# A change to a kernel

A Trainium2 kernel in Tile. Each change is traced through the code before it is run; then its result is given, and at the end why.

## The inputs

From the reference program:

~~~python
D_MODEL = 2048
BATCH = 1
SEQ = 256
DEPTH = 1
LRU_WIDTH = D_MODEL
LRU_HEADS = 16
LRU_HEAD_DIM = LRU_WIDTH // LRU_HEADS
CONV_W = 4
LRU_C = 8.0
HEAD_DIM = 128
N_Q_HEADS = 16
N_KV_HEADS = 4
GQA_GROUP = N_Q_HEADS // N_KV_HEADS
WINDOW = 128
ATTN_WIDTH = N_Q_HEADS * HEAD_DIM
KV_WIDTH = N_KV_HEADS * HEAD_DIM
N_BRANCHES = 2
C_IN = 2 * LRU_WIDTH + ATTN_WIDTH + 2 * KV_WIDTH + N_BRANCHES * D_MODEL
SPLITS = tuple(np.cumsum([LRU_WIDTH, LRU_WIDTH, ATTN_WIDTH, KV_WIDTH, KV_WIDTH]).tolist())
FFN_HIDDEN = int(math.ceil(8 * D_MODEL / 3 / 256) * 256)
N_MOD = 6
EPS = 1e-6
kernel_name = "hybrid_rglru_swa_sink_adaln_block"
_drawn_inputs = setup_inputs
def setup_inputs(seed: int = 0) -> dict:
    key = jax.random.key(seed)
    ks = jax.random.split(key, 24)
    f32 = jnp.float32
    def nrm(k, shape, scale):
        return jax.random.normal(k, shape, f32) * scale
    a0 = jax.random.uniform(ks[11], (DEPTH, LRU_WIDTH), f32, 0.9, 0.999)
    p0 = a0 ** (1.0 / LRU_C)
    lru_lambda = jnp.log(p0) - jnp.log1p(-p0)
    return {
        "x": nrm(ks[0], (BATCH, SEQ, D_MODEL), 1.0),
        "c": nrm(ks[1], (BATCH, D_MODEL), 1.0),
        "ada_w": nrm(ks[2], (DEPTH, D_MODEL, N_MOD * D_MODEL), D_MODEL ** -0.5),
        "ada_b": nrm(ks[3], (DEPTH, N_MOD * D_MODEL), 0.01),
        "norm1_g": 1.0 + nrm(ks[4], (DEPTH, D_MODEL), 0.02),
        "w_in": nrm(ks[5], (DEPTH, D_MODEL, C_IN), D_MODEL ** -0.5),
        "b_in": nrm(ks[6], (DEPTH, C_IN), 0.01),
        "conv_w": nrm(ks[7], (DEPTH, CONV_W, LRU_WIDTH), CONV_W ** -0.5),
        "conv_b": nrm(ks[8], (DEPTH, LRU_WIDTH), 0.01),
        "lru_wa": nrm(ks[9], (DEPTH, LRU_HEADS, LRU_HEAD_DIM, LRU_HEAD_DIM), LRU_HEAD_DIM ** -0.5),
        "lru_ba": nrm(ks[10], (DEPTH, LRU_WIDTH), 0.01),
        "lru_wx": nrm(ks[12], (DEPTH, LRU_HEADS, LRU_HEAD_DIM, LRU_HEAD_DIM), LRU_HEAD_DIM ** -0.5),
        "lru_bx": nrm(ks[13], (DEPTH, LRU_WIDTH), 0.01),
        "lru_lambda": lru_lambda,
        "sinks": nrm(ks[14], (DEPTH, N_Q_HEADS), 0.5),
        "w_lru_out": nrm(ks[15], (DEPTH, LRU_WIDTH, D_MODEL), LRU_WIDTH ** -0.5),
        "w_attn_out": nrm(ks[16], (DEPTH, ATTN_WIDTH, D_MODEL), ATTN_WIDTH ** -0.5),
        "w_o": nrm(ks[17], (DEPTH, D_MODEL, D_MODEL), D_MODEL ** -0.5),
        "norm2_g": 1.0 + nrm(ks[18], (DEPTH, D_MODEL), 0.02),
        "w_ffn_in": nrm(ks[19], (DEPTH, D_MODEL, 2 * FFN_HIDDEN), D_MODEL ** -0.5),
        "w_ffn_out": nrm(ks[20], (DEPTH, FFN_HIDDEN, D_MODEL), FFN_HIDDEN ** -0.5),
        "final_g": 1.0 + nrm(ks[21], (D_MODEL,), 0.02),
    }
def setup_inputs(seed=0):
    import zlib
    import numpy as np
    out = dict(_drawn_inputs(seed))
    spreads = {}
    factors = {'ada_b': 2.782,
     'norm1_g': 4.259,
     'b_in': 4.816,
     'conv_b': 5.821,
     'lru_ba': 40.35,
     'lru_bx': 27.97,
     'sinks': 7.97,
     'norm2_g': 4.583,
     'final_g': 7.701}
    for name, (base, spread) in spreads.items():
        noise = np.random.default_rng([zlib.crc32(name.encode()), seed]).standard_normal(out[name].shape)
        drawn = base * np.exp(spread * noise) if base else spread * noise
        out[name] = __import__('jax').numpy.asarray(drawn.astype(out[name].dtype))
    for name, factor in factors.items():
        out[name] = (out[name] * factor).astype(out[name].dtype)
    return out
~~~

## The kernel

This version passes the check below. Parts that the changes do not touch are left out, as marked.

~~~python
import math
from contextlib import ExitStack
import concourse.bass as bass
import concourse.tile as tile
from concourse import mybir
from concourse.masks import make_identity
from concourse._compat import with_exitstack
F32 = mybir.dt.float32
F32R = mybir.dt.float32r
AF = mybir.ActivationFunctionType
ALU = mybir.AluOpType
AX = mybir.AxisListType
PSUM = bass.MemoryType.PSUM
P = 128
D = 2048
S = 256
NK = D // P
# ... lines 18 to 22 left out
CH = 1024
# ... lines 24 to 26 left out
V_CB = V_CW + 64
V_BA, V_BX, V_LAM = V_CB + 16, V_CB + 32, V_CB + 48
V_ADA = V_CB + 64
V_SINK = V_ADA + 96
# ... lines 31 to 38 stand in the diff
N_PIECES, N_F, K_FIRST = 3, 4, 2
H_0 = 2.0
H_US = 0.07
AHEAD_T = 2.5
SLACK = (2.0, 2.0, 3.0)
LATE = 1.0
# ... lines 45 to 47 left out
SEVEN = tuple(range(6, 36, 4))
SEVEN_1, SLAB_7 = (4, 6, 10, 12), 1
SLAB_G = 4
# ... lines 51 to 57 stand in the diff
    ctx: ExitStack, tc, vecs, x_t, x_r, ada_k, ada_t, w_in, bv_row, bm_row, lru_w, w_lru, w_att, w_o,
    w_f1, w_f2a, w_f2d, w_f2b, w_f2c, fg_row, out,
):
    nc = tc.nc
# ... lines 62 to 71 stand in the diff
        used["b4"] -= b4
        used["m"] -= m
    def b4(name, dt=F32, shape=(4, S)):
        used["b4"] += 1
        return bp.tile([P, *shape], dt, tag="b4", name=name)
    def h_tiles(name):
        ts = [bp.tile([P, 2, 2, S], F32R, tag="b4", name=f"{name}{i}") for i in range(N_H)]
        return [[ts[kt // 2][:, kt % 2, i, :] for i in range(2)] for kt in range(NK)]
    def sum_bank(name):
        return ps.tile([P, 512], F32, tag="bank", name=name)
    def wtile(name):
        return ps.tile([P, 2, S], F32, tag="bank", name=name)
    def mtile(name):
        used["m"] += 1
# ... lines 86 to 88 left out
    def rows(t):
        return slice(t * P, (t + 1) * P)
    def early_root():
        nc.scalar.activation(sp.tile([P, 1], F32, tag="st", name="early"), eps_t, AF.Sqrt)
    vec = const.tile([P, NV], F32, name="vec")
    nc.sync.dma_start(vec, vecs)
    def load_x(name):
        ts = []
        for q in range(4):
            t = b4(f"{name}{q}")
            nc.sync.dma_start(t, x_t[:, 4 * q:4 * q + 4, :])
            ts.append(t)
        return ts
# ... lines 102 to 111 left out
    def keep_warm(n, of_w=False):
        warm = in_rows_of(wtile("warm")) if of_w else mtile("warm")
        for _ in range(n):
            nc.tensor.matmul(warm[:, 0:P], lhsT=ones, rhs=ones, start=True, stop=True)
        free(m=0 if of_w else 1)
    keep_warm(N_WARM[0])
# ... lines 118 to 126 stand in the diff
            crow_of(i).rearrange("p (j n) -> p j n", n=P), ident.unsqueeze(1).broadcast_to([P, 4, P]),
            cact[:, 4 * i:4 * i + 4].unsqueeze(2).broadcast_to([P, 4, P]), op=ALU.mult,
        )
        c_ps.append(mtile(f"c_ps{i}"))
# ... lines 131 to 140 left out
    def c_rows(a, b):
        for i in range(a, b):
            nc.vector.tensor_copy(crow_of(i), c_ps[i])
            free(m=1)
# ... lines 145 to 159 left out
    clock = {"pe": 0.0, "dve": 0.0, "act": 0.0, "dma": 0.0, "slack": SLACK[0]}
    def charge(dve=0.0, act=0.0):
        clock["dve"] = max(clock["dve"], clock["pe"]) + dve
        clock["act"] = max(clock["act"], clock["pe"]) + act
    def load_time(cols):
        clock["dma"] = max(clock["dma"], clock["pe"]) + cols * T_DMA
        return clock["dma"] + 2
    posts = []
    streams = []
    sides = []
    def run_posts():
        for g in list(posts):
            try:
                charge(*next(g))
            except StopIteration:
                posts.remove(g)
    class Side:
        def __init__(self, gen, most=1):
            self.gen, self.most = gen, most
            self.cost = next(gen)
        def fits(self):
            c = self.cost
            return all(n == 0 or used[k] + n <= room[k] for k, n in zip(("b4", "m"), c[2:4])) and (len(c) < 5 or c[4]())
        def advance(self, force=False):
            if self.cost is None or not (force or self.fits()):
                return False
            charge(*self.cost[:2])
            self.cost = next(self.gen, None)
            return True
        def finish_to(self, there):
            while not there():
                assert self.advance(True)
        def finish(self, meanwhile):
            while self.cost is not None:
                if not self.advance():
                    clock["pe"] += 1
                    meanwhile()
    def run_sides(end):
        for s in sides:
            for _ in range(s.most):
                if s.cost is None:
                    break
                if max(clock["dve"], clock["pe"]) + s.cost[0] > end + clock["slack"]:
# ... lines 203 to 205 left out
                if max(clock["act"], clock["pe"]) + s.cost[1] > end + clock["slack"] or not s.advance():
                    break
    class Item:
        def __init__(self, src, cols, mm, post=None, keep=False, weight=1, used=None, before=()):
            self.src, self.cols, self.mm, self.post, self.keep, self.weight = src, cols, mm, post, keep, weight
            self.used, self.before = slice(*(used or (0, cols))), list(before)
            self.sums = None
    items = []
    live = {}
    at = {"fill": 0, "add": 0, "load": 0, "made": 0, "hi": 0, "lo": 0}
# ... lines 216 to 221 left out
    def do_load(i):
        src, cols = items[i].src, items[i].cols
# ... lines 224 to 226 left out
        raw = wp.tile([P, CH], F32, tag="raw", name=f"raw{i}", bufs=AHEAD - 1)
        cs = items[i].used
        nc.sync.dma_start(raw[:, cs], src)
        live[i] = [raw, None, None, load_time(cs.stop - cs.start)]
# ... lines 231 to 237 left out
    def do_hi(i):
# ... lines 239 to 241 left out
        else:
            hi = wp.tile([P, CH], F32R, tag="hi", name=f"hi{i}", bufs=N_HI)
        nc.scalar.copy(hi[:, cs], live[i][0][:, cs])
        clock["act"] = max(clock["act"], live[i][3])
        charge(0, (cs.stop - cs.start) * T_ACT)
        live[i][1], live[i][3] = hi, clock["act"]
    def do_lo(i):
        cs, keep = items[i].used, items[i].keep
        if keep:
            lo = b4(f"lo{i}", F32R, (CH,))
        else:
            lo = wp.tile([P, CH], F32R, tag="lo", name=f"lo{i}", bufs=N_LO)
        raw, hi = live[i][0], live[i][1]
        nc.vector.tensor_tensor(lo[:, cs], raw[:, cs], f32(hi[:, cs]), op=ALU.subtract)
        clock["dve"] = max(clock["dve"], live[i][3])
        charge((cs.stop - cs.start) * T_DVE, 0)
        live[i][2], live[i][3] = lo, clock["dve"]
    def upto(what, fn, n):
        while at[what] < min(n, len(items)):
            fn(at[what])
            at[what] += 1
    def step(i):
        it = items[i]
        if not items[min(i + N_LO, len(items)) - 1].keep:
            run_posts()
        upto("load", do_load, i + AHEAD)
        upto("made", do_made, i + N_MADE)
        upto("hi", do_hi, i + N_HI)
        upto("lo", do_lo, i + N_LO)
        if items[min(i + N_LO, len(items)) - 1].keep:
# ... lines 272 to 276 left out
        for h in streams:
            h.fetch()
        _, hi, lo, t = live.pop(i)
        clock["pe"] = max(clock["pe"], t)
        end = clock["pe"] + it.cols * T_PE * it.weight
        it.mm(hi, lo)
        run_sides(end)
        clock["pe"] = end
        if it.post is not None:
            posts.append(it.post())
# ... lines 287 to 293 left out
    def add_slab(slab, name, act, k0, k1, post, in_rows=False, before=None, late=0):
        banks = []
        def products(a, b):
            def go(hi, lo):
                if a == k0 + late and before is not None:
                    before()
                if a == k0:
                    banks.extend(wtile(f"{name}_{k0}_{i}") for i in range(2))
# ... lines 302 to 304 left out
                for kt, f in parts:
# ... lines 306 to 308 left out
                    if in_rows:
                        w = (hi[:, c0:c0 + 512], lo[:, c0:c0 + 512])
                        mm3(banks[f].rearrange("p j n -> p (j n)"), (ah[:, rows(f)], al[:, rows(f)]), w, first, last)
# ... lines 312 to 315 left out
        for a in range(k0, k1, 2):
            b = min(a + 2, k1)
            items.append(Item(
# ... lines 319 to 321 left out
    def seven(loads, block, by_k, act, bank, begin, end, post=None):
        got = {}
        where = {(k, n): (k, n * 512) if by_k else (n, k * 512) for k in range(2) for n in range(2)}
        def products(*jobs):
            def go(hi, lo):
                for a, c0, to in jobs:
                    shared = to in "pqru"
                    w = [h[:, c0:c0 + 512] for h in (hi, lo)]
# ... lines 330 to 336 stand in the diff
            for j in range(2):
                nc.gpsimd.dma_start(got["x"][:, j * 512:(j + 1) * 512], block(j, j), accum_op=ALU.add)
        def first(i):
            return got["x"], 0
        def second(i):
# ... lines 342 to 348 stand in the diff
        plain = ((0, (0, 0), "p"), (1, (1, 0), "00"), (6, (1, 1), "01"))
        for l in range(2):
            jobs = [(a, where[kn][1], to) for a, kn, to in plain if where[kn][0] == l]
            cs = [where[kn][1] for _, kn, _ in plain if where[kn][0] == l]
            used = (min(cs), max(cs) + 512)
            items.append(Item(
                loads[l][:, slice(*used)], CH, products(*jobs), weight=0.25 * len(jobs), used=used,
            ))
        items.append(Item(first, CH, products((3, 0, "r"), (5, 512, "u")), weight=0.5))
        items[-1].sums = fill, add
        items.append(Item(second, CH, products((4, 0, "q"), (2, 512, "10")), post, weight=0.5))
    def sums_of(to, a11, a12, a21, a22):
        s1, s2, s3, s4 = (to[:, i, :] for i in range(SUMS))
        nc.vector.tensor_tensor(s1, a21, a22, op=ALU.subtract)
        nc.vector.tensor_tensor(s3, a11, a21, op=ALU.subtract)
# ... lines 364 to 424 stand in the diff
    def x_norm(kt, n):
        x = xT[kt // 4][:, kt % 4:kt % 4 + n, :]
        nc.vector.tensor_tensor(x, x, rx.unsqueeze(1).broadcast_to([P, n, S]), op=ALU.mult)
        normed.update(range(kt, kt + n))
    hx = {}
    def h_f32(kt):
        tj = hx[kt] = sp.tile([P, S], F32, tag="t2", name=f"hx{kt}")
        nc.scalar.activation(
            tj, xT[kt // 4][:, kt % 4, :], AF.Identity, bias=modc[:, 0, kt:kt + 1], scale=modc[:, 1, kt:kt + 1],
# ... lines 434 to 437 left out
    def modulated():
        for kt in range(2):
# ... lines 440 to 448 left out
        for kt in range(2, NK):
# ... lines 450 to 458 left out
        free(b4=4)
# ... lines 460 to 463 left out
    def start_post(i, s, last):
        def post(banks):
# ... lines 466 to 474 left out
            if i == 0 and s == SL_V:
                free(b4=1)
            if not last:
                return
            if s != SL_V:
                for j in range(4):
                    for t in range(2):
                        nc.tensor.transpose(banks[j // 2][:, j % 2, rows(t)], a[:, t, j * P:(j + 1) * P], ident)
                for j in range(4):
                    v = V_BIN + 4 * s + j
                    nc.scalar.activation(acc[s][:, j, :], banks[j // 2][:, j % 2, :], AF.Identity, bias=vec[:, v:v + 1])
                yield 0, 1.7
            ready.add(s)
        return post
    def piece_ready(i):
# ... lines 490 to 496 stand in the diff
    def load_bias():
        bvb.append(b4("bvb", F32, (512,)))
        nc.sync.dma_start(bvb[0], bv_row.partition_broadcast(P))
    class First:
# ... lines 501 to 508 left out
        def products(self, kt, n):
            if kt == 0:
                self.banks.append([
                    wtile(f"w{n}_{i}") if n < 2 else mtile(f"w{n}_{i}").rearrange("p (j n) -> p j n", n=S)
                    for i in range(2)
                ])
            for t in range(2):
                nc.tensor.matmul(
                    in_rows_of(self.banks[n][t]), lhsT=hx[kt][:, rows(t)], rhs=self.w[kt, n],
                    start=kt == 0, stop=kt == K_FIRST - 1, skip_group_check=True,
                )
            if n % 2:
                free(b4=1)
        def post(self, n):
            for _ in start_post(0, self.slabs[n], False)(self.banks[n]):
                pass
            if n > 1:
                free(m=2)
    def cuts():
        ends, t = [[0] * len(START)], 0.0
        for i in range(N_PIECES):
            row = []
            for n, k0 in enumerate(ends[-1]):
                k1 = K_FIRST if i == 0 and n < N_F else k0 + 1
                while not (i == 0 and n < N_F) and k1 < NK and k1 + 1 <= H_0 + H_US * (t + (k1 - k0) * T_PE * 512):
# ... lines 534 to 536 left out
                row.append(k1)
            ends.append(row)
# ... lines 539 to 546 left out
                piece_ready(i) if s == START[0] else load_bias if (i, s) == (0, SL_K) else None,
            )
    gate_d = {m: dp.tile([NK, P], F32, name=f"gate_d{m}") for m in (2, 5)}
    def ada_to(*ms):
# ... lines 551 to 557 stand in the diff
        nc.tensor.transpose(ps[0:NK, 0:P], modc[:, m, :], ident)
        row = sp.tile([P, S], F32, tag="t2", name=f"g{m}_row")
        nc.scalar.copy(row[0:NK, 0:P], ps[0:NK, 0:P])
        free(m=1)
# ... lines 562 to 566 left out
    def decay(_):
        lam = vec[:, V_LAM:V_LAM + NK]
# ... lines 569 to 575 left out
        nc.scalar.activation(z_, z_, AF.Exp, scale=-1.0)
# ... lines 577 to 592 left out
        nc.vector.tensor_scalar(psp, psp, 8.0, None, op0=ALU.mult)
        ready.add("decay")
    y_hi, y_lo = {}, {}
# ... lines 596 to 602 stand in the diff
            yield 1.3, 0
            h = 4 * g + j
            cw = lambda k: vec[:, V_CW + 16 * k + h:V_CW + 16 * k + h + 1]
            nc.vector.tensor_scalar(
                uc[:, j, :], u[:, j, :], cw(3), vec[:, V_CB + h:V_CB + h + 1], op0=ALU.mult, op1=ALU.add
            )
            for k in range(3):
                d = 3 - k
                nc.vector.scalar_tensor_tensor(
                    uc[:, j, d:], u[:, j, :S - d], cw(k), uc[:, j, d:], op0=ALU.mult, op1=ALU.add
                )
        waiting = []
        def sigmoids():
            for ps, dst, i, vb in waiting:
                for j in range(2):
                    h = 4 * g + 2 * i + j
                    nc.scalar.activation(dst[:, 2 * i + j, :], ps[:, j, :], AF.Sigmoid, bias=vec[:, vb + h:vb + h + 1])
            waiting.clear()
            free(m=2)
        for i in range(2):
# ... lines 623 to 625 left out
            for w, dst, vb in ((0, r, V_BA), (1, ig, V_BX)):
                ps = mtile(f"lr{g}{w}{i}").rearrange("p (j n) -> p j n", n=S)
                for j in range(2):
                    nc.tensor.matmul(
                        ps[:, j, :], lhsT=lw[:, w, 2 * i + j, :], rhs=uc[:, 2 * i + j, :],
                        start=j == 0, stop=True, skip_group_check=True,
                    )
                waiting.append((ps, dst, i, vb))
        free(b4=1)
# ... lines 635 to 639 left out
        for j in range(4):
# ... lines 641 to 643 left out
            nc.scalar.activation(a[:, j, :], r[:, j, :], AF.Exp, scale=nsp[:, h:h + 1])
            nc.scalar.activation(r[:, j, :], r[:, j, :], AF.Tanh, scale=psp[:, h:h + 1])
# ... lines 646 to 659 left out
        free(b4=5)
# ... lines 661 to 666 left out
        free(b4=1)
        y_hi[g], y_lo[g] = yh, yl
    masks = []
    def make_mask():
        mask = sp.tile([P, 256], F32, tag="rx", name="mask", bufs=1)
        masks.append(mask)
# ... lines 673 to 681 left out
    at_hi, at_lo = {}, {}
    def attention(g):
# ... lines 684 to 687 left out
        sink = vec[:, V_SINK + 4 * g:V_SINK + 4 * g + 4]
        for blk in range(2):
# ... lines 690 to 694 left out
            for i in range(4 // per):
# ... lines 696 to 701 left out
                pss.append(ps)
            yield 0.6 * (blk + 1), 0
            if blk == 1:
                used["b4"] -= 1
            sc = b4(f"sc{g}{blk}", F32, (4, nkeys))
            free(m=blk + 1)
# ... lines 708 to 723 left out
            for j in range(4):
                nc.scalar.activation(sc[:, j, :], sc[:, j, :], AF.Exp, bias=nm[:, j:j + 1], accum_out=den[:, j:j + 1])
# ... lines 726 to 732 left out
            for kb in range(blk + 1):
# ... lines 734 to 736 left out
                pts.append(pt)
            yield 0, 0.55 * (blk + 1)
            for kb in range(blk + 1):
                pT = sp.tile([P, 512], F32, tag="t2", name=f"pT{g}{blk}{kb}")
                nc.scalar.copy(pT, pts[kb])
                pTs.append(pT)
            free(m=blk + 1)
# ... lines 744 to 748 left out
            dst = slice(blk * P, (blk + 1) * P)
            yield 0, 0.55
            nc.scalar.copy(oh[:, :, dst], pov)
            yield 0.6, 0
            nc.vector.tensor_tensor(ol[:, :, dst], pov, f32(oh[:, :, dst]), op=ALU.subtract)
            free(m=1)
        free(b4=2)
        at_hi[g], at_lo[g] = oh, ol
    def mixers(todo):
        for f, g in todo:
# ... lines 759 to 761 left out
    def load_gate_bias(s):
        def before():
            bias[s] = sp.tile([P, 512], F32, tag="bm", name=f"bm{s}", bufs=1)
            nc.sync.dma_start(bias[s], bm_row[(s - SL_GL) * 512:(s - SL_GL + 1) * 512].partition_broadcast(P))
        return before
    def gate_post(s, i, to):
        def post(banks):
            dst, b = b4(f"gate{s}", F32, (2, 512)), bias.pop(s)
            for t in range(2):
                nc.vector.tensor_tensor(dst[:, t, :], in_rows_of(banks[t]), b, op=ALU.add)
            yield 1.4, 0
            nc.scalar.activation(dst, dst, AF.Sigmoid)
            to[i] = dst
# ... lines 775 to 778 left out
            nc.vector.tensor_tensor(g[:, t, :], in_rows_of(banks[t]), g[:, t, :], op=ALU.mult)
    def lru_post(s):
        def post(banks):
# ... lines 782 to 790 stand in the diff
    def turned(rows_, name):
        pts = [mtile(f"{name}{i}").rearrange("p (j n) -> p j n", n=S) for i in range(2)]
        for j in range(4):
            for t in range(2):
                nc.tensor.transpose(pts[j // 2][:, j % 2, rows(t)], rows_[:, t, j * P:(j + 1) * P], ident)
        return pts
    def parts_of(pts, hi, lo):
# ... lines 798 to 802 left out
        free(m=2)
        yield 1.4, 0
    def att_post(s):
        def post(banks):
# ... lines 807 to 816 left out
            free(b4=2)
# ... lines 818 to 820 left out
    def of(his, los, until=None):
        def act(kt):
            g = kt // 4
            while until is not None and g not in los:
                assert until(g), (used, [x.cost for x in mix])
            while until is None and g not in los:
# ... lines 827 to 832 left out
    aact = of(at_hi, at_lo, lambda g: force(g))
# ... lines 834 to 838 left out
    def first_gate():
        gate_rows(2)
        for h in range(2):
            g1.append(b4(f"g1{h}", F32, (CH,)))
# ... lines 843 to 845 left out
    x1d = dp.tile([S, D], F32, name="x1d")
    xr, x1T, pts = [], {}, {}
    ss2 = const.tile([P, 2, 4], F32, name="ss2")
    def load_rows(s):
        def before():
# ... lines 851 to 857 stand in the diff
    def g1_of(s):
        return g1[s // 2][:, s % 2 * 512:(s % 2 + 1) * 512]
    def o_post(s):
        def post(banks):
# ... lines 862 to 872 left out
            for t in range(2):
                nc.scalar.activation(y[:, t, :], xr[s][:, t, :], AF.Square, accum_out=ss2[:, t, s:s + 1])
            keep_rows(s)
            free(b4=1)
# ... lines 877 to 881 left out
    def hold_sides():
        clock["slack"] = -1e9
        return 0, 0
    items[-2].before.append(hold_sides)
    def turn(p, of_w=False):
        pt = wtile(f"pt{p}") if of_w else mtile(f"pt{p}").rearrange("p (j n) -> p j n", n=S)
        for j in range(2):
            for t in range(2):
                c = (2 * p + j) % 4 * P
                nc.tensor.transpose(pt[:, j, rows(t)], xr[p // 2][:, t, c:c + P], ident)
        pts[p] = (pt, 0 if of_w else 1)
    def turned_copy(p, eng):
        pt, m = pts.pop(p)
        x1T[p] = b4(f"x1T{p}", F32, (2, S))
        eng(x1T[p], pt)
        free(m=m)
    h2, h_sum = {}, {}
    def second_norm(banks):
        sides[:] = [ada]
        clock["slack"] = SLACK[1]
        hh = h2["parts"] = h_tiles("h2_")
# ... lines 903 to 905 left out
        for t in range(2):
            nc.vector.tensor_tensor(y[:, t, :], in_rows_of(banks[t]), g1_of(3), op=ALU.mult)
            nc.vector.tensor_tensor(xr[3][:, t, :], xr[3][:, t, :], y[:, t, :], op=ALU.add)
            nc.scalar.activation(y[:, t, :], xr[3][:, t, :], AF.Square, accum_out=ss2[:, t, 3:4])
# ... lines 910 to 916 left out
        nc.scalar.activation(sr, sr, AF.Sqrt, bias=eps_t, scale=1.0 / D)
# ... lines 918 to 920 left out
        r2, diag = b4("r2")[:, 0, :], y[:, 0, 0:S]
        nc.vector.tensor_scalar(diag[:, rows(0)], ident, sr[:, 0:1], None, op0=ALU.mult)
        nc.scalar.activation(diag[:, rows(1)], ident, AF.Copy, scale=sr[:, 1:2])
# ... lines 924 to 927 left out
        def scaled(p, r):
            if p in pts:
                (pt, m), x1T[p] = pts.pop(p), b4(f"x1T{p}", F32, (2, S))
            else:
                pt, m = x1T[p], 0
            for j in range(2):
                nc.vector.scalar_tensor_tensor(
                    x1T[p][:, j, :], pt[:, j, :], modc[:, 4, 2 * p + j:2 * p + j + 1], r, op0=ALU.mult, op1=ALU.mult
                )
            free(m=m)
        def high(p):
            for j in range(2):
                kt = 2 * p + j
                nc.scalar.activation(hh[kt][0], x1T[p][:, j, :], AF.Identity, bias=modc[:, 3, kt:kt + 1])
        def low(p):
            for j in range(2):
                kt = 2 * p + j
                nc.vector.scalar_tensor_tensor(
                    hh[kt][1], x1T[p][:, j, :], modc[:, 3, kt:kt + 1], f32(hh[kt][0]),
                    op0=ALU.add, op1=ALU.subtract,
                )
        def rest():
# ... lines 950 to 957 left out
            for k in SEVEN_1:
                x = x1T[k // 2]
                for j in range(2):
                    nc.scalar.activation(x[:, j, :], x[:, j, :], AF.Identity, bias=modc[:, 3, k + j:k + j + 1])
                yield 0, 1.0
                hs = sp.tile([P, 512], F32, tag="t2", name=f"hs{k}").rearrange("p (i n) -> p i n", n=P)
                sums_of(hs, x[:, 0, rows(0)], x[:, 1, rows(0)], x[:, 0, rows(1)], x[:, 1, rows(1)])
# ... lines 965 to 980 left out
        posts.append(rest())
    f_hi, f_lo, f_sum, silu = {}, {}, {}, {}
    def h2act(kt):
        return h2["parts"][kt]
# ... lines 985 to 991 left out
    def up_f_post(s):
        def post(banks):
            sg = silu.pop(s)
# ... lines 995 to 998 left out
            pts = turned(sg, f"ft{s}_")
            yield 0, 0
            yield from f_parts(s, pts)
        return post
# ... lines 1003 to 1009 stand in the diff
        plain_ = [j for j in range(2) if j not in seven_]
        if plain_:
# ... lines 1012 to 1018 stand in the diff
        if plain_:
            nc.vector.tensor_tensor(fc[:, 1], pts[plain_[0]], f32(fc[:, 0]), op=ALU.subtract)
            f_hi[s], f_lo[s] = fc[:, 0], fc[:, 1]
        for j in seven_:
            fs = f_sum[4 * s + 2 * j]
            sums_of(fs[:, 3:7, :], fs[:, 0, :], fs[:, 1, :], pts[j][:, 0, P:], fs[:, 2, :])
        free(m=2)
        yield 1.5, 0
    def add_pair(s):
        banks, v = {}, {}
        def bank(to):
            if to not in banks:
                banks[to] = sum_bank(f"f{to}_{s}")
            return banks[to]
        def plain(k, n):
            def go(hi, lo):
                for t in range(2):
                    for kt in (k, k + 1):
                        c0 = (kt - k) * 512
                        a = [h[:, rows(t)] for h in h2act(kt)]
                        mm3(bank(f"{t}{n}"), a, (hi[:, c0:c0 + 512], lo[:, c0:c0 + 512]), kt == 0, kt == NK - 1)
            return go
        def act(k):
            def of_a(a):
                if a > 2:
                    return [h_sum[k][:, h, a - 3, :] for h in range(2)]
                return [h[:, rows(a // 2)] for h in h2act(k + (a > 0))]
# ... lines 1046 to 1052 stand in the diff
            nc.vector.tensor_tensor(x[:, 0, :], banks["q"], g[:, 0, :], op=ALU.add)
            nc.vector.tensor_tensor(g[:, 1, :], banks["u"], x[:, 0, :], op=ALU.add)
            yield 1.3, 0
            nc.vector.tensor_tensor(x[:, 1, :], banks["r"], g[:, 1, :], op=ALU.subtract)
            nc.vector.tensor_tensor(x[:, 0, :], banks["r"], x[:, 0, :], op=ALU.subtract)
            yield 1.3, 0
        def gated_rows():
# ... lines 1060 to 1066 left out
            free(b4=1)
            yield 4.0, 1.4
            yield 0, 0
            pts = turned(x, f"ft{s}_")
            free(b4=1)
            yield 0, 0
            yield from f_parts(s, pts)
        start = len(items)
# ... lines 1075 to 1078 left out
        for k in [next(kinds[c]) for c in turns]:
# ... lines 1080 to 1087 left out
            for n in range(2):
                items.append(Item(loads[n], CH, plain(k, n), gated_rows if (k, n) == (others[-1], 1) else None))
        if s == SLAB_G:
            items[start + 2].before.append(all_modulations)
# ... lines 1092 to 1104 left out
    def x2_of(t, a, b):
        return fin["x2", t, a // CH][:, a % CH:(b - 1) % CH + 1]
    def g2_of(a, b):
        return fin["g2", a // CH][:, a % CH:(b - 1) % CH + 1]
    def fg_of(a, b):
        return fin["fg", a // CH][:, a % CH:(b - 1) % CH + 1]
# ... lines 1111 to 1114 left out
    def fetch(h, *what):
        def stage():
            cs = slice(h * CH, (h + 1) * CH)
            for t in what:
                if t == "fg":
                    x = fin["fg", h] = bp.tile([P, CH], F32, tag="b4", name=f"fg{h}")
                    nc.sync.dma_start(x, fg_row[cs].partition_broadcast(P))
                elif t == "g2":
                    x = fin["g2", h] = bp.tile([P, CH], F32, tag="b4", name=f"g2{h}")
                    nc.sync.dma_start(x, gate_half(5, h))
                else:
                    x = fin["x2", t, h] = bp.tile([P, CH], F32, tag="b4", name=f"x2{t}{h}")
                    nc.sync.dma_start(x, x1d[rows(t), cs])
            return 0, 0
        return stage
    def out_products(jobs, t2=(0, 1), hold=None, after=None):
        def go(hi, lo):
            if hold is not None:
# ... lines 1133 to 1148 left out
    def seven_last(k, n, src):
# ... lines 1150 to 1158 left out
        def own(to):
# ... lines 1160 to 1193 left out
        free(b4=2)
# ... lines 1195 to 1197 left out
    def add_block(t, ps, c0, cols, dst=None):
# ... lines 1199 to 1201 left out
        dst = x2 if dst is None else dst
        nc.vector.tensor_tensor(dst, y, x2, op=ALU.add)
# ... lines 1204 to 1207 left out
        nc.scalar.activation(y, x2, AF.Square, accum_out=fin["ss"][:, t, n:n + 1])
# ... lines 1209 to 1227 left out
    for n, src in ((0, w_f2a), (2, w_f2d)):
        start = len(items)
        kinds = {"7": iter(SEVEN), "-": iter(k for k in range(0, EARLY, 2) if k not in SEVEN)}
        turns = [next(kinds[c]) for c in TURNS]
        for k in turns + list(range(EARLY, NH if n == 0 else EARLY, 2)):
# ... lines 1233 to 1235 left out
            for kt in (k, k + 1):
                items.append(Item(
                    src[kt], CH, out_products([(kt, n, 0), (kt, n + 1, 512)]), blocks(0, 2) if kt == NH - 1 else None,
                ))
        end = len(items)
        if n == 0:
            items[end - 12].before.append(fetch(0, "g2", 0, 1))
        else:
            items[start + 8].before.append(fetch(0, "fg"))
            items[end - 14].before.append(fetch(1, "g2", 0, 1))
            items[end - 6].before.append(fetch(1, "fg"))
    for i, k in enumerate(range(EARLY, NH, 2)):
        items.append(Item(
            w_f2b[i], CH, out_products([(k, 2, 0), (k + 1, 2, 512)]), blocks(2, 3) if k == NH - 2 else None,
        ))
    held = []
    def root(t, ss, bias):
        r = sp.tile([P, 1], F32, tag="r3", name=f"r3{t}")
        nc.scalar.activation(r, ss, AF.Sqrt, bias=bias, scale=1.0 / D)
        return r
    def finish_first():
        for _ in residual(0, 3):
# ... lines 1258 to 1262 left out
        o, late = out[rows(0), :], x2_of(0, 1536, D)
        nc.scalar.activation(fin["x2", 0, 0], fin["x2", 0, 0], AF.Copy, scale=r)
        nc.sync.dma_start(o[:, :CH], fin["x2", 0, 0])
        nc.vector.scalar_tensor_tensor(late, late, r, fg_of(1536, D), op0=ALU.mult, op1=ALU.mult)
        nc.vector.tensor_scalar(x2_of(0, CH, 1536), x2_of(0, CH, 1536), r, None, op0=ALU.mult)
        nc.sync.dma_start(o[:, CH:], fin["x2", 0, 1])
# ... lines 1269 to 1272 left out
    def last_rows():
        for i in range(2):
            ps = fin["late", i] = wtile(f"late{i}")[:, 0, :]
            for n, (hi, lo, (kt, _, c0)) in enumerate(held):
                mm3(
                    ps, [a[:, rows(1)] for a in fact(kt)], [w[:, c0 + i * 256:c0 + (i + 1) * 256] for w in (hi, lo)],
                    n == 0, n == len(held) - 1,
                )
    def finish_last():
        ss = fin["ss"][:, 1, :]
        a, b = 1536, 1792
        y, _ = add_block(1, fin["late", 0], a, 256)
        nc.scalar.activation(y, x2_of(1, a, b), AF.Square, accum_out=ss[:, 3:4])
        z = b4("z")[:, 0, :]
        y, _ = add_block(1, fin["late", 1], b, 256, z)
        nc.scalar.activation(y, z, AF.Square, accum_out=ss[:, 4:5])
        pre = sp.tile([P, 1], F32, tag="st", name="st31")
        nc.vector.tensor_reduce(pre, ss[:, 0:4], axis=AX.X, op=ALU.add)
        nc.vector.tensor_scalar(pre, pre, 1.0 / D, EPS, op0=ALU.mult, op1=ALU.add)
        nc.vector.tensor_tensor(x2_of(1, a, b), x2_of(1, a, b), fg_of(a, b), op=ALU.mult)
        nc.vector.tensor_tensor(x2_of(1, b, D), z, fg_of(b, D), op=ALU.mult)
        r = root(1, ss[:, 4:5], pre)
        nc.vector.reciprocal(r, r)
        for i in (0, 2, 3, 1):
            cs = slice(i * 512, (i + 1) * 512)
            x2 = x2_of(1, cs.start, cs.stop)
            if i == 0:
                nc.scalar.activation(x2, x2, AF.Copy, scale=r)
            else:
                nc.vector.tensor_scalar(x2, x2, r, None, op0=ALU.mult)
            if i == 3:
                nc.sync.dma_start(out[rows(1), CH:], fin["x2", 1, 1])
            elif i < 2:
                nc.scalar.dma_start(out[rows(1), cs], x2)
    for i, k in enumerate(range(EARLY, NH, 2)):
        items.append(Item(
            w_f2c[i], CH,
            out_products([(k, 3, 0), (k + 1, 3, 512)], (0,), held, last_rows if k == NH - 2 else None), keep=True, weight=0.5,
        ))
    todo = iter([(decay, 0)] + [(f, g) for f in (lru, attention) for g in range(4)])
# ... lines 1313 to 1329 stand in the diff
    for t in range(2):
        for q in (2, 3):
            nc.tensor.matmul(
                ssc[:, t:t + 1], lhsT=sqx[q][:, 0, rows(t)], rhs=ones[:, 0:1], start=q == 2, stop=q == 3,
# ... lines 1334 to 1336 left out
    nc.scalar.activation(rc, ssc[:, 0:2], AF.Sqrt, bias=eps_t, scale=1.0 / D)
    free(m=1)
    sum_first(NK // 2, NK)
    def until(cols):
        while not cols <= cols_done:
            ada.advance(True)
    ada.advance(True)
    ada.advance(True)
    nc.vector.reciprocal(rc, rc)
    diag = sqx[0][:, 2, :]
    nc.vector.tensor_scalar(diag[:, rows(0)], ident, rc[:, 0:1], None, op0=ALU.mult)
    nc.scalar.activation(diag[:, rows(1)], ident, AF.Copy, scale=rc[:, 1:2])
    rx_ps = mtile("rx_ps")[:, 0:S]
    nc.tensor.matmul(rx_ps, lhsT=ones, rhs=diag, start=True, stop=True)
    keep_warm(N_WARM[2])
    rx = sp.tile([P, S], F32, tag="rx", name="rx", bufs=1)
    nc.scalar.copy(rx, rx_ps)
    dst = modc[:, 1, 0:1]
    nc.vector.tensor_tensor_reduce(
        out=sqx[0][:, 1, 0:P], in0=sc_ps, in1=ident, op0=ALU.mult, op1=ALU.add, scale=1.0,
        scalar=vec[:, V_ADA + NK:V_ADA + NK + 1], accum_out=dst,
    )
    nc.vector.scalar_tensor_tensor(dst, dst, 1.0, vec[:, V_N1:V_N1 + 1], op0=ALU.add, op1=ALU.mult)
# ... lines 1360 to 1362 left out
    nc.vector.scalar_tensor_tensor(x0, x0, dst, rx_ps, op0=ALU.mult, op1=ALU.mult)
    hx[0] = sp.tile([P, S], F32, tag="t2", name="hx0")
    nc.vector.tensor_scalar(hx[0], x0, modc[:, 0, 0:1], None, op0=ALU.add)
    normed.update((0, 1))
    free(b4=6, m=1)
    for n in range(N_F):
        begin.products(0, n)
    for _ in range(3):
        hmod.advance(True)
# ... lines 1372 to 1378 stand in the diff
    hmod.finish_to(lambda: 1 in h_done)
    upto("hi", do_hi, 1)
    upto("lo", do_lo, 1)
    hmod.advance(True)
    for n in range(2):
# ... lines 1384 to 1390 stand in the diff
    upto("hi", do_hi, 3)
# ... lines 1392 to 1400 stand in the diff
    run_posts()
    assert not posts
    finish_first()
    finish_last()
def _layout(i):
# ... lines 1406 to 1408 left out
    def slabs(w):
        n = w.shape[1] // 512
        return w.reshape(NK, P, n, 512).transpose(2, 1, 0, 3).reshape(n, P, NK * 512)
    def pairs(w):
        return w.reshape(-1, 2, P, 512).transpose(0, 2, 1, 3).reshape(-1, P, CH)
# ... lines 1414 to 1421 left out
    a_t = np.stack([ada_w[:, m * D:(m + 1) * D].T.reshape(NK, P, D) for m in ADA_T])
    lru = np.stack([f("lru_wa")[0], f("lru_wx")[0]]).reshape(2, 4, 4, P, P).transpose(1, 3, 0, 2, 4)
    w2 = f("w_ffn_out")[0]
    a_k = ada_w[:, D:D + P].reshape(2, NK // 2, P, P).transpose(0, 2, 1, 3)
    made = {
        "vecs": vecs, "x_t": f("x")[0].T.reshape(NK, P, S).transpose(1, 0, 2), "x_r": f("x")[0], "ada_k": a_k,
        "ada_t": a_t,
        "w_in": slabs(f("w_in")[0]), "bv_row": f("b_in")[0, 6656:7168], "bm_row": f("b_in")[0, 7168:], "lru_w": lru,
        "w_lru": slabs(f("w_lru_out")[0]), "w_att": slabs(f("w_attn_out")[0]), "w_o": slabs(f("w_o")[0]),
        "w_f1": slabs(f("w_ffn_in")[0]), "w_f2a": w2[:, :CH].reshape(NH, P, CH),
        "w_f2d": w2[:EARLY * P, CH:].reshape(EARLY, P, CH),
        "w_f2b": pairs(w2[EARLY * P:, CH:CH + 512]), "w_f2c": pairs(w2[EARLY * P:, CH + 512:]),
        "fg_row": f("final_g"),
    }
    return {k: np.ascontiguousarray(v) for k, v in made.items()}
def kernel(**inputs):
# ... lines 1438 to 1441 left out
    for name, a in _layout(inputs).items():
        arrays[f"in_{name}_dram"] = a
        args.append(
            nc.dram_tensor(f"in_{name}_dram", a.shape, mybir.dt.from_np(a.dtype), kind="ExternalInput").ap()
        )
    args.append(nc.dram_tensor("out_dram", (S, D), F32, kind="ExternalOutput").ap())
# ... lines 1448 to 1450 left out
    return r.results[0]["out_dram"].reshape(1, S, D)
~~~

## The check

Each version is built for the chip and then run in the instruction-level simulator with its race detector on. The run must end, and the outputs must be finite and agree with the reference within bounds. A version can fail by a data race, a semaphore race, a deadlock, NaN or inf, wrong values, a read of memory that it has not written, or a refusal by the build. The simulator fills memory that was never written with NaN and refuses most reads of bytes that still belong to an earlier tile. Tile gives a tile its slot at its first write; tiles of one tag take their slots in the order in which the code first writes them, while other ready work may be reordered; a deadlock over slots is found when the kernel is built. The race detector takes semaphore waits and drains, with what follows from them, as order. Queue order serves between TensorE's matmuls and transposes, except in the row-tile case below; on another engine it does not order a compute instruction's write after an earlier compute instruction's read, whatever the distance. It also counts as data races, when nothing orders them, two engines on one PSUM bank and 32-partition quadrant, reads included; two matmuls from different row tiles of one tiling mode into one bank and quadrant; and two Pool instructions in which different Q7 cores both read or both write the same 16 partitions, the cores being counted from each operand's start partition. A wait on an engine's compute instruction covers its earlier compute instructions. Most reads of SBUF or PSUM bytes last written under another tensor's name are refused, padding included.

## Change 1, to the kernel above

~~~diff
--- before.py
+++ after.py
@@ -31,8 +31,8 @@
 NV = V_SINK + 16
 SL_U, SL_LG, SL_Q, SL_K, SL_V, SL_GL, SL_GA = 0, 4, 8, 12, 13, 14, 18
 ADA_T = (0, 1, 2, 3, 4, 5)
-AHEAD, N_HI, N_LO, N_ADA, N_B4 = 6, 4, 3, 2, 25
-N_H, N_C = 8, 2
+AHEAD, N_HI, N_LO, N_ADA, N_B4 = 6, 4, 3, 2, 21
+N_H, N_EARLY = 8, 1
 N_K = 1
 N_WARM = (6, 15, 5)
 N_WARM_2 = (2, 5)
@@ -51,7 +51,6 @@
 TURNS_1 = {1: "---7-77-"}
 TURNS = "--7-7-7-7-7-7-7-7-"
 EARLY = NH - 2 * N_HOLD
-N_SPARE = 5
 T_PE, T_DVE, T_ACT, T_DMA = 2.62 / 1024, 1.13 / 1024, 0.95 / 1024, 1.46 / 1024
 @with_exitstack
 def hybrid_layer(
@@ -62,10 +61,24 @@
     ctx.enter_context(tc.manual_schedule())
     const = ctx.enter_context(tc.tile_pool(name="const", bufs=1))
     wp = ctx.enter_context(tc.tile_pool(name="wp", bufs=1))
-    bp = ctx.enter_context(tc.tile_pool(name="bp", bufs=N_B4 + N_H + N_ADA + N_C))
+    bp = ctx.enter_context(tc.tile_pool(name="bp", bufs=N_B4 + N_H))
     sp = ctx.enter_context(tc.tile_pool(name="sp", bufs=2))
     ps = ctx.enter_context(tc.tile_pool(name="ps", bufs=8, space=PSUM))
     dp = ctx.enter_context(tc.tile_pool(name="dp", bufs=1, space=bass.MemoryType.DRAM))
+    pools = {}
+    def open_pool(kind, bufs):
+        guard = tc.tile_pool(name=kind, bufs=bufs, side="right", reuse_waits="tile")
+        pools[kind] = ctx.enter_context(ExitStack()), None
+        stack = pools[kind][0]
+        pools[kind] = stack, stack.enter_context(guard)
+    def close_pool(kind):
+        pools.pop(kind)[0].close()
+    def wide(kind, name):
+        return pools[kind][1].tile([P, D], F32, tag="b8", name=name)
+    def late(name, dt=F32, shape=(CH,)):
+        return pools["late"][1].tile([P, *shape], dt, tag="b4", name=name)
+    open_pool("rows", N_ADA + 1)
+    open_pool("early", N_EARLY)
     used = {"b4": 0, "m": 0}
     room = {"b4": N_B4 - 1, "m": 4}
     def free(b4=0, m=0):
@@ -118,9 +131,9 @@
     cact = const.tile([P, NK], F32, name="cact")
     nc.scalar.activation(cact, vec[:, V_C:V_C + NK], AF.Silu)
     early_root()
-    crow = [bp.tile([P, CH], F32, tag="b4", name=f"crow{j}") for j in range(N_C)]
+    crow = wide("rows", "crow")
     def crow_of(i):
-        return crow[i // 2][:, i % 2 * 512:(i % 2 + 1) * 512]
+        return crow[:, i * 512:(i + 1) * 512]
     c_ps = []
     for i in range(4):
         nc.vector.tensor_tensor(
@@ -330,7 +343,7 @@
                     mm3(bank(to), act(a), w, begin and shared, end and shared)
             return go
         def fill():
-            x = got["x"] = bp.tile([P, CH], F32, tag="b4", name="wx")
+            x = got["x"] = late("wx")
             for j in range(2):
                 nc.gpsimd.dma_start(x[:, j * 512:(j + 1) * 512], block(0, 1))
         def add():
@@ -342,7 +355,7 @@
             def raw(*kn):
                 l, c0 = where[kn]
                 return live[i - 3 + l][0][:, c0:c0 + 512]
-            y = bp.tile([P, CH], F32, tag="b4", name="wy")
+            y = late("wy")
             nc.vector.tensor_tensor(y[:, 0:512], got["x"][:, 0:512], raw(1, 1), op=ALU.add)
             nc.vector.tensor_tensor(y[:, 512:], y[:, 0:512], raw(1, 0), op=ALU.add)
             return y, 1.3
@@ -364,61 +377,57 @@
         nc.vector.tensor_tensor(s2, s1, a11, op=ALU.subtract)
         nc.vector.tensor_tensor(s4, a12, s2, op=ALU.add)
     modc = const.tile([P, 6, NK], F32, name="modc")
-    class Halves:
+    class Rows:
         def __init__(self, srcs):
-            self.srcs, self.got, self.n, self.own = srcs, [], 0, 0
-            self.spare, self.limit, self.ahead = lambda: False, len(srcs), AHEAD_T
+            self.srcs, self.got, self.n = srcs, [], 0
+            self.most = {"rows": N_ADA, "early": N_EARLY}
+            self.limit, self.ahead = len(srcs), AHEAD_T
         def fetch(self):
-            while self.n < min(len(self.srcs), self.limit) and clock["dma"] < clock["pe"] + self.ahead:
-                if self.own < N_ADA:
-                    t = bp.tile([P, CH], F32, tag="b4", name=f"aw{self.n}")
-                    self.own += 1
-                    kind = "own"
-                elif self.spare():
-                    t = b4(f"aw{self.n}", F32, (CH,))
-                    kind = "b4"
-                else:
+            while self.n < self.limit and clock["dma"] < clock["pe"] + self.ahead:
+                kind = next((k for k, n in self.most.items() if n > 0), None)
+                if kind is None:
                     return
+                self.most[kind] -= 1
+                t = wide(kind, f"aw{self.n}")
                 nc.sync.dma_start(t, self.srcs[self.n])
                 self.n += 1
-                self.got.append((t, kind, load_time(CH)))
+                self.got.append((t, kind, load_time(D)))
         def here(self):
             return bool(self.got) and self.got[0][2] < clock["pe"] + LATE
         def take(self):
             t, kind, _ = self.got.pop(0)
-            if kind == "own":
-                self.own -= 1
-            else:
-                free(b4=1)
+            if kind in self.most:
+                self.most[kind] += 1
             return t
     cols_done = set()
-    def ada_cols(todo, halves):
+    def ada_cols(todo, wrows):
         yield 0, 0
         for group in todo:
-            for j in range(2):
-                for m, kt in group:
-                    v = V_ADA + m * NK + kt
-                    dst = modc[:, m, kt:kt + 1]
-                    if not halves.got:
-                        halves.fetch()
-                    yield CH * T_DVE + 0.1, 0, 0, 0, halves.here
-                    r = halves.take()
-                    nc.vector.tensor_tensor_reduce(
-                        out=r, in0=r, in1=crow[j], op0=ALU.mult, op1=ALU.add, scale=1.0,
-                        scalar=dst if j else vec[:, v:v + 1], accum_out=dst,
-                    )
-                    halves.fetch()
             for m, kt in group:
+                v = V_ADA + m * NK + kt
+                dst = modc[:, m, kt:kt + 1]
+                if not wrows.got:
+                    wrows.fetch()
+                yield D * T_DVE + 0.1, 0, 0, 0, wrows.here
+                r = wrows.take()
+                nc.vector.tensor_tensor_reduce(
+                    out=r, in0=r, in1=crow, op0=ALU.mult, op1=ALU.add, scale=1.0,
+                    scalar=vec[:, v:v + 1], accum_out=dst,
+                )
+                wrows.fetch()
                 if m in (1, 4):
                     g, dst = (V_N1 if m == 1 else V_N2) + kt, modc[:, m, kt:kt + 1]
                     nc.vector.scalar_tensor_tensor(dst, dst, 1.0, vec[:, g:g + 1], op0=ALU.add, op1=ALU.mult)
                 cols_done.add((m, kt))
+        close_pool("lw")
+        close_pool("rows")
+        open_pool("late", 2 * (N_ADA + 1 + N_EARLY))
     h = h_tiles("h")
     def hact(kt):
         while kt not in h_done:
             if not hmod.advance() and not ada.advance():
                 clock["pe"] += 1
-                halves.fetch()
+                wrows.fetch()
         return h[kt]
     normed = set()
     h_done = set()
@@ -490,7 +499,10 @@
         def before():
             if i == N_PIECES - 1:
                 sides[:0] = mix
-                halves.spare = lambda: False
+                del wrows.most["early"]
+                room["b4"] += 2 * N_EARLY
+                close_pool("early")
+                open_pool("lw", 2 * N_EARLY)
                 clock["slack"] = SLACK[2]
         return before
     bvb = []
@@ -551,7 +563,7 @@
         while not {(m, kt) for m in ms for kt in range(NK)} <= cols_done:
             if not ada.advance():
                 clock["pe"] += 1
-                halves.fetch()
+                wrows.fetch()
     def gate_rows(m):
         ada_to(m)
         ps = mtile(f"g{m}_ps")
@@ -596,7 +608,8 @@
     def lru(g):
         yield 0, 0, 4, 0, lambda: {SL_U + g, SL_LG + g, "decay"} <= ready
         u, gate = acc[SL_U + g], acc[SL_LG + g]
-        lw = b4(f"lw{g}", F32, (2, 4, P))
+        used["b4"] += 1
+        lw = pools["lw"][1].tile([P, 2, 4, P], F32, tag="b4", name=f"lw{g}")
         uc, r, ig = b4(f"uc{g}"), b4(f"r{g}"), b4(f"ig{g}")
         nc.sync.dma_start(lw, lru_w[g])
         for j in range(4):
@@ -782,9 +795,6 @@
             clock["slack"] = SLACK[1]
             if s == 3:
                 free(b4=8)
-                halves.spare = lambda: len(halves.got) - halves.own < N_SPARE and not h2 and (
-                    len(at_lo) == 4 or used["b4"] + 4 <= room["b4"]
-                )
             gated(banks, gl[s])
             yield 1.4, 0
         return post
@@ -851,7 +861,7 @@
             xr.append(b4(f"xr{s}", F32, (2, 512)))
             nc.sync.dma_start(xr[s], x_r[:, s * 512:(s + 1) * 512].rearrange("(t p) n -> p t n", p=P))
             if s == 3:
-                ada_to(3, 4)
+                ada_to(3, 4, 5)
         return before
     def keep_rows(s):
         nc.sync.dma_start(x1d[:, s * 512:(s + 1) * 512].rearrange("(t p) n -> p t n", p=P), xr[s])
@@ -1003,7 +1013,8 @@
     def f_parts(s, pts):
         seven_ = [j for j in range(2) if 4 * s + 2 * j in SEVEN]
         if not seven_:
-            fh, fl = b4(f"fh{s}", F32R), b4(f"fl{s}", F32R)
+            new = late if s == 9 else b4
+            fh, fl = (new(f"f{p}{s}", F32R, (4, S)) for p in "hl")
             yield from parts_of(pts, fh, fl)
             f_hi[s], f_lo[s] = fh, fl
             return
@@ -1012,7 +1023,7 @@
             fc = b4(f"fc{s}", F32R, (2, 2, S))
             nc.scalar.copy(fc[:, 0], pts[plain_[0]])
         for j in seven_:
-            fs = f_sum[4 * s + 2 * j] = b4(f"fs{s}{j}", F32, (8, P))
+            fs = f_sum[4 * s + 2 * j] = (late if s == 8 else b4)(f"fs{s}{j}", F32, (8, P))
             nc.scalar.copy(fs[:, 0:2, :], pts[j][:, :, 0:P])
             nc.scalar.copy(fs[:, 2, :], pts[j][:, 1, P:])
         yield 0, 1.3
@@ -1046,7 +1057,7 @@
             return of_a
         def shared():
             for i in range(2):
-                v[i] = b4(f"v{i}_{s}", F32, (2, 512))
+                v[i] = late(f"v{i}_{s}", F32, (2, 512))
             g, x = v[0], v[1]
             nc.scalar.copy(g[:, 0, :], banks["p"])
             yield 0, 0.6
@@ -1313,17 +1324,15 @@
     mix = [Side(mixers(todo)) for _ in range(2)]
     cols = [[(m, kt) for m in (1, 0) if m == 0 or kt >= N_K] for kt in range(NK)]
     cols += [[(m, kt), (m, kt + 1)] for m in (2, 4, 3, 5) for kt in range(0, NK, 2)]
-    halves = Halves([
-        ada_t[ADA_T.index(m), kt, :, j * CH:(j + 1) * CH] for group in cols for j in range(2) for m, kt in group
-    ])
-    ada = Side(ada_cols(cols, halves), 3)
+    wrows = Rows([ada_t[ADA_T.index(m), kt] for group in cols for m, kt in group])
+    ada = Side(ada_cols(cols, wrows), 3)
     hmod = Side(modulated(), 2)
     def fetch_to(n):
-        halves.spare, halves.limit, halves.ahead = lambda: halves.n < n, n, 1e9
-        halves.fetch()
-    fetch_to(2)
+        wrows.limit, wrows.ahead = n, 1e9
+        wrows.fetch()
+    fetch_to(1)
     begin.load(0)
-    fetch_to(6)
+    fetch_to(3)
     begin.load(1)
     sum_first(0, NK // 2)
     ssc = mtile("ssc")
@@ -1372,7 +1381,7 @@
     upto("load", do_load, 2)
     until({(0, 1), (1, 1)})
     hmod.advance(True)
-    fetch_to(10)
+    fetch_to(5)
     for n in range(N_F):
         begin.products(1, n)
     upto("load", do_load, AHEAD - 1)
@@ -1384,7 +1393,7 @@
         begin.post(n)
     upto("hi", do_hi, 2)
     until({(0, 2), (1, 2)})
-    fetch_to(14)
+    fetch_to(7)
     begin.post(2)
     hmod.finish_to(lambda: 2 in h_done)
     upto("lo", do_lo, 2)
@@ -1392,9 +1401,8 @@
     upto("lo", do_lo, 3)
     begin.post(3)
     clock.update(pe=T_START[0], dve=T_START[1], act=T_START[1])
-    halves.spare = lambda: len(halves.got) - halves.own < N_SPARE
-    halves.limit, halves.ahead = len(halves.srcs), AHEAD_T
-    streams.append(halves)
+    wrows.limit, wrows.ahead = len(wrows.srcs), AHEAD_T
+    streams.append(wrows)
     sides.extend((hmod, ada))
     for i in range(len(items)):
         step(i)
~~~

### Trace

1. Hunks in order.
- Constants: N_B4 25→21; N_C goes, N_EARLY = 1 comes; N_SPARE goes.
- `bp` shrinks to N_B4 + N_H. Right-side pools "rows" (3 × tag "b8") and "early" (1) open, with helpers `wide` and `late`.
- `crow` becomes one [P, 2048] tile.
- `seven`: wx and wy move to `late`.
- `Halves` becomes `Rows`: whole 2048-wide rows and one reduce per column. At its end `ada_cols` closes "lw" and "rows" and opens "late".
- `piece_ready` swaps "early" for "lw" and raises `room["b4"]` by 2.
- `lru`: lw comes from the "lw" pool.
- The spare rule goes, and `ada_to(3, 4)` becomes `ada_to(3, 4, 5)`.
- The fs tile of s 8, the f tiles of s 9 and the v tiles go to `late`.
- Start: `fetch_to` limits become 1, 3, 5, 7.

2. Space. Before, `bp` had 25+8+2+2 = 37 slots of 4 KiB, 148 KiB. After: 29 × 4 = 116, rows 3 × 8 = 24, early 8; total 148. Swapping early for lw gives 2 × 4 = 8, the same. Closing lw and rows gives back 32, and late is 2*(2+1+1) = 8 × 4 = 32. No phase grows by a byte.

3. Closing order on the right side. Open order is rows, early. Early closes first, lw takes its place, then lw closes before rows, then late opens. Each close is of the newest right-side pool. `close_pool` pops the entry, and the outer `ctx` later closes an already empty ExitStack, which does nothing.

4. `crow`. `crow_of(i)` yields columns i*512 to i*512+512 for i = 0..3, covering 0..2047. `c_rows` copies into all four quarters before the reduces, as `c_rows(a, b)` did for two tiles; its calls are left out. The rows pool has 3 slots: crow for good, and N_ADA = 2 rows, which `most["rows"] = 2` enforces.

5. Sources. `a_t` is (6, NK, P, D), so `ada_t[ADA_T.index(m), kt]` is [128, 2048], matching `wide`. The old list gave two halves per column in group order (all first halves, then all second). The new list and the new loop both run `for m, kt in group`, so row n is consumed by column n. The reduce takes `scalar=vec[:, v:v + 1]` and writes the complete sum to `dst` at once; all operands are SBUF fp32, in place as before. The `+1` and gain step for m in (1, 4) follows its own sum on the same engine through tracked tiles.

6. Can a forced `take` find `got` empty? First groups: [(0,0)], [(1,1),(0,1)], [(1,2),(0,2)]. `fetch_to(1)` loads (0,0); `fetch_to(3)` adds one rows tile and, rows now being at 0, the early tile. The first `ada.advance(True)` runs from `yield 0, 0` to the yield for (0,0); the second reduces it. `until({(0,1),(1,1)})` reduces two more; the generator then stands at the yield for (1,2), where its fetch did nothing under limit 3. `fetch_to(5)` then brings two before `until({(0,2),(1,2)})`, and `fetch_to(7)` two more. (0,0), which hx[0] needs, is summed in those two advances, where earlier a further half was needed in unseen code; an extra forced advance there would take (1,1), already fetched. No empty pop on the printed lines.

7. Bound on n. Columns: 16 + 15 + 64 = 95; the limit becomes `len(wrows.srcs)`, so `srcs[self.n]` stays inside.

8. Slot reuse for rows. `take` raises `most`, and before any fetch the reduce that reads r is emitted in the same generator stretch; `wrows.fetch()` comes after it. The next DMA into that slot thus has its reader already issued, and Tile gives it the wait. No wait runs forward.

9. Closing early while an early tile is still in `got`. `del wrows.most["early"]` stops new ones; `take` has `if kind in self.most`, so an outstanding tile can be read after `close_pool("early")`. Could lw overwrite it first? lw is first written in `lru(g)`, which needs `{SL_U + g, SL_LG + g, "decay"} <= ready`; the two slab keys come from posts of the last piece, many items later, while `ada` may take up to 3 columns per step and serves `got` in order. So in program order the read is very likely ahead of the lw write. `reuse_waits="tile"` names a per-tile wait; whether the builder counts an access traced after the close is not printed, and the Trainium skill does not say. This remains a risk, not a finding.

10. When `ada_cols` ends. Its last `cols_done.add` and the three pool calls lie in the same `next`. `ada_to(3, 4, 5)` in `load_rows(3)` forces that point, so late exists before the up projection. Must lw be finished by then? If ada ended before the last `lru`, `pools["lw"]` would be missing. Ninety-five columns cost about 2.36 each on DVE, roughly 220 in the model's clock, and the w_lru products precede `load_rows`; `sides[:0] = mix` also places mixers ahead of ada. Ending late is plausible, and forced only at `load_rows(3)`. The gate of m = 5 later finds its columns done.

11. `late` before it opens? `seven` is called while items are built, but `fill` and `second` run at step time, `fill` through the `sums` hooks. The first sevens belong to slab 1 of the up projection, after `load_rows(3)` at slab 3 of w_o. `fill` runs ahead by an unseen distance; a whole up slab 0 lies between.

12. Late's 8 slots. Long-lived: s = 8 has kt pairs 32 and 34, and only 34 is in SEVEN, so one fs; s = 9 has 36 and 38, neither in SEVEN, so fh and fl. That is 3. v holds 2 per pair until gated. This leaves 3 for wx and wy at the worst. The main pool at the last slab: 8 h2, 4 sum tiles if those are b4 tiles, and 20 − 3 = 17 f tiles, 29 of 29. Before, 8 + 4 + 20 + 2 + 3 = 37 of 37: the same margin, merely split. The split lets no tile borrow from the other side, but the demand matches each part.

13. `used` accounting. `late` does not count, while the `free(b4=1)` lines for v remain, so `used` falls low; by then only `ada` is in `sides`, already finished, so nothing consults it harmfully. For lw, `used["b4"] += 1` pairs with `free(b4=1)`.

14. `room` = 20 + 2 = 22 against 21 ordinary slots plus 2 lw slots. If `used` reached 22 with no lw live, the 22nd tile would find 21 slots and could wait on a later release: a slot deadlock. After lw is freed in `lru`, its count can be taken by a tile from `bp`. Whether the peak arrives depends on attention's and lru's left-out requests; the printed lines show no such peak. This is the second open risk.

15. Weighing. Sizes, order of closing, fetch limits and column order close. What remains is possible rather than certain: slots in `bp` when lw is idle (deadlock, found at build), then the early tile read after its pool closed. The riskiest new access is that read; the `ready` guard in `lru` puts lw's write well behind it. The forecast is a pass, with a slot deadlock the likeliest alternative.

Verdict before the run: it passes the check (chance of passing: 66 in 100).

### Result

The version passed the check. It also gave the right result on a Trainium2 chip.

## Why change 1 passed

A near version deadlocked:

~~~text
DeadlockException: Deadlock detected!
Tile wy_9929 (needed by I-9930, InstTensorTensor from kernel.py::346) is waiting for a slot of tag 'b4' of pool 'bp' (bufs=23); all of that tag's slots are held by fc1_7625, fc2_8007, fc3_8394, fc4_8776, fc5_9158, fc6_9540, fc7_9922, fh0_7248, fl0_7249, fs11_7627, fs21_8009, fs31_8396, fs41_8778, fs51_9160, fs61_9542, fs71_9924, hs10_7246, hs12_7333, hs4_7056, hs6_7144, wx_9722, wx_9771, wx_9879.
Tile raw471_10006 (needed by I-10007, InstDMACopy from kernel.py::229) is waiting for a slot of tag 'raw' of pool 'wp' (bufs=5); all of that tag's slots are held by raw462_9826, raw463_9853, raw466_9927, raw467_9953, raw470_9990.
[cut]
~~~

From that version to this one (the hunks that bear on the fault; 3 others are left out):

~~~diff
--- before.py
+++ after.py
@@ -32,6 +32,6 @@
 SL_U, SL_LG, SL_Q, SL_K, SL_V, SL_GL, SL_GA = 0, 4, 8, 12, 13, 14, 18
 ADA_T = (0, 1, 2, 3, 4, 5)
-AHEAD, N_HI, N_LO, N_ADA, N_B4 = 6, 4, 3, 2, 23
-N_H, N_C = 4, 1
+AHEAD, N_HI, N_LO, N_ADA, N_B4 = 6, 4, 3, 2, 21
+N_H, N_EARLY = 8, 1
 N_K = 1
 N_WARM = (6, 15, 5)
@@ -62,9 +62,22 @@
     const = ctx.enter_context(tc.tile_pool(name="const", bufs=1))
     wp = ctx.enter_context(tc.tile_pool(name="wp", bufs=1))
-    bp = ctx.enter_context(tc.tile_pool(name="bp", bufs=N_B4))
-    dd = ctx.enter_context(tc.tile_pool(name="dd", bufs=N_H + N_ADA + N_C))
+    bp = ctx.enter_context(tc.tile_pool(name="bp", bufs=N_B4 + N_H))
     sp = ctx.enter_context(tc.tile_pool(name="sp", bufs=2))
     ps = ctx.enter_context(tc.tile_pool(name="ps", bufs=8, space=PSUM))
     dp = ctx.enter_context(tc.tile_pool(name="dp", bufs=1, space=bass.MemoryType.DRAM))
+    pools = {}
+    def open_pool(kind, bufs):
+        guard = tc.tile_pool(name=kind, bufs=bufs, side="right", reuse_waits="tile")
+        pools[kind] = ctx.enter_context(ExitStack()), None
+        stack = pools[kind][0]
+        pools[kind] = stack, stack.enter_context(guard)
+    def close_pool(kind):
+        pools.pop(kind)[0].close()
+    def wide(kind, name):
+        return pools[kind][1].tile([P, D], F32, tag="b8", name=name)
+    def late(name, dt=F32, shape=(CH,)):
+        return pools["late"][1].tile([P, *shape], dt, tag="b4", name=name)
+    open_pool("rows", N_ADA + 1)
+    open_pool("early", N_EARLY)
     used = {"b4": 0, "m": 0}
     room = {"b4": N_B4 - 1, "m": 4}
@@ -76,6 +89,6 @@
         return bp.tile([P, *shape], dt, tag="b4", name=name)
     def h_tiles(name):
-        ts = [dd.tile([P, 4, 2, S], F32R, tag="b8", name=f"{name}{i}") for i in range(N_H)]
-        return [[ts[kt // 4][:, kt % 4, i, :] for i in range(2)] for kt in range(NK)]
+        ts = [bp.tile([P, 2, 2, S], F32R, tag="b4", name=f"{name}{i}") for i in range(N_H)]
+        return [[ts[kt // 2][:, kt % 2, i, :] for i in range(2)] for kt in range(NK)]
     def sum_bank(name):
         return ps.tile([P, 512], F32, tag="bank", name=name)
@@ -331,5 +344,5 @@
             return go
         def fill():
-            x = got["x"] = bp.tile([P, CH], F32, tag="b4", name="wx")
+            x = got["x"] = late("wx")
             for j in range(2):
                 nc.gpsimd.dma_start(x[:, j * 512:(j + 1) * 512], block(0, 1))
@@ -343,5 +356,5 @@
                 l, c0 = where[kn]
                 return live[i - 3 + l][0][:, c0:c0 + 512]
-            y = bp.tile([P, CH], F32, tag="b4", name="wy")
+            y = late("wy")
             nc.vector.tensor_tensor(y[:, 0:512], got["x"][:, 0:512], raw(1, 1), op=ALU.add)
             nc.vector.tensor_tensor(y[:, 512:], y[:, 0:512], raw(1, 0), op=ALU.add)
@@ -399,4 +420,7 @@
                     nc.vector.scalar_tensor_tensor(dst, dst, 1.0, vec[:, g:g + 1], op0=ALU.add, op1=ALU.mult)
                 cols_done.add((m, kt))
+        close_pool("lw")
+        close_pool("rows")
+        open_pool("late", 2 * (N_ADA + 1 + N_EARLY))
     h = h_tiles("h")
     def hact(kt):
@@ -476,4 +500,8 @@
             if i == N_PIECES - 1:
                 sides[:0] = mix
+                del wrows.most["early"]
+                room["b4"] += 2 * N_EARLY
+                close_pool("early")
+                open_pool("lw", 2 * N_EARLY)
                 clock["slack"] = SLACK[2]
         return before
@@ -833,5 +862,5 @@
             nc.sync.dma_start(xr[s], x_r[:, s * 512:(s + 1) * 512].rearrange("(t p) n -> p t n", p=P))
             if s == 3:
-                ada_to(3, 4)
+                ada_to(3, 4, 5)
         return before
     def keep_rows(s):
@@ -985,5 +1014,6 @@
         seven_ = [j for j in range(2) if 4 * s + 2 * j in SEVEN]
         if not seven_:
-            fh, fl = b4(f"fh{s}", F32R), b4(f"fl{s}", F32R)
+            new = late if s == 9 else b4
+            fh, fl = (new(f"f{p}{s}", F32R, (4, S)) for p in "hl")
             yield from parts_of(pts, fh, fl)
             f_hi[s], f_lo[s] = fh, fl
@@ -994,5 +1024,5 @@
             nc.scalar.copy(fc[:, 0], pts[plain_[0]])
         for j in seven_:
-            fs = f_sum[4 * s + 2 * j] = b4(f"fs{s}{j}", F32, (8, P))
+            fs = f_sum[4 * s + 2 * j] = (late if s == 8 else b4)(f"fs{s}{j}", F32, (8, P))
             nc.scalar.copy(fs[:, 0:2, :], pts[j][:, :, 0:P])
             nc.scalar.copy(fs[:, 2, :], pts[j][:, 1, P:])
@@ -1028,5 +1058,5 @@
         def shared():
             for i in range(2):
-                v[i] = b4(f"v{i}_{s}", F32, (2, 512))
+                v[i] = late(f"v{i}_{s}", F32, (2, 512))
             g, x = v[0], v[1]
             nc.scalar.copy(g[:, 0, :], banks["p"])
~~~

The easiest place to break was the slot count at the up projection. The rule comes from the message: once all slots of a tag in a pool are held, the next tile of that tag waits until one is released.

In the near version `bp` had 23 slots. The message lists 23 holders: fc1 to fc7, fs11 to fs71, fh0, fl0, four hs tiles and three wx tiles. wy needed a 24th. The raw wait in the message likely follows from it. That version's `dd` pool, 7 slots of 8 KiB, kept room for crow and the two ada rows that no b4 tile could use.

Both layouts total 148 KiB; the release is what differs. `ada_to(3, 4, 5)` finishes the ada columns, then `close_pool("lw")`, `close_pool("rows")` and `open_pool("late", 2 * (N_ADA + 1 + N_EARLY))` turn the 32 KiB of both pools into 8 slots, where wx, wy, v, the s = 8 fs and the s = 9 fh and fl now go.

At the same point `bp` holds the 20 non-wx tiles and 8 h2 tiles, 28 of 29, and `late` holds three wx and wy, 4 of 8. fc8 then makes 29.

The trace in hindsight. The forecast was right. 

Step 12 decided it: 8 + 4 + 17 = 29 tiles in the main pool, with three long-lived tiles moved to `late`. The message confirms four hs tiles and the f tiles up to s = 7. Steps 2 and 3 gave the byte totals and the closing order.

Step 12 rested on left-out releases, and its allowance of wx and wy was estimated. Step 11 left the distance of `fill` open, and step 10 the early end of `ada`. The pass settles, for this kernel, these doubts and those of steps 9 (a tile read after its pool closes) and 14 (`room` at 22).

To carry over. When tiles of one pool are split between pools, or a pool is closed and its space reopened, count the live tiles per pool and tag at the fullest point, and find what puts the old pool's last use ahead of the new pool's first write.
